# A change to a kernel

A Trainium2 kernel in Tile. Each change is traced through the code before it is run; then its result is given, and at the end why.

## The inputs

From the reference program:

~~~python
D_MODEL = 1024
BATCH = 1
SEQ = 1024
DEPTH = 1
MEM_LEN = 256
NORM_EPS = 1e-6
MASK_VALUE = -1e30
TINY = 1e-30
HG_HEADS = 4
HG_DK = 128
HG_DV = 128
HG_WIDTH = HG_HEADS * HG_DK
HG_VWIDTH = HG_HEADS * HG_DV
HG_CHUNK = 64
DA_HEADS = 4
DA_DK = 64
DA_DV = 2 * DA_DK
DA_WIDTH = DA_HEADS * 2 * DA_DK
DA_VWIDTH = DA_HEADS * DA_DV
Q_BLOCK = 128
ALIBI_MAX_BIAS = 8.0
RW_HEADS = 8
RW_HEAD = 64
RW_WIDTH = RW_HEADS * RW_HEAD
RW_DECAY_RANK = 64
RW_A_RANK = 64
RW_GATE_RANK = 128
RW_COLS = 3 * RW_WIDTH + RW_DECAY_RANK + RW_A_RANK + RW_GATE_RANK
RW_GN_EPS = 64e-5
RW_SPLITS = (RW_WIDTH, 2 * RW_WIDTH, 3 * RW_WIDTH, 3 * RW_WIDTH + RW_DECAY_RANK,
             3 * RW_WIDTH + RW_DECAY_RANK + RW_A_RANK)
N_BRANCH = 3
BRANCH_WIDTH = 512
OFF_HG_F = HG_WIDTH
OFF_HG_I = 2 * HG_WIDTH
OFF_HG_G = OFF_HG_I + HG_VWIDTH
OFF_DA_Q = OFF_HG_G + HG_VWIDTH
OFF_DA_K = OFF_DA_Q + DA_WIDTH
OFF_DA_V = OFF_DA_K + DA_WIDTH
OFF_RW = OFF_DA_V + DA_VWIDTH
XA_HEADS = 4
D_FF = 2816
~~~

The reference program's inputs, by name, type and shape:

~~~text
x: float32 [1, 1024, 1024]
mem: float32 [1, 256, 1024]
norm_mix_g: float32 [1, 1024]
w_in: float32 [1, 1024, 8448]
b_gate: float32 [1, 3072]
hgrn_lb_param: float32 [1, 512]
hgrn_norm_g: float32 [1, 512]
diff_lambda: float32 [1, 4, 64]
diff_subln_g: float32 [1, 128]
rwkv_mu: float32 [1, 1792]
rwkv_w0: float32 [1, 512]
rwkv_w_up: float32 [1, 64, 512]
rwkv_a0: float32 [1, 512]
rwkv_a_up: float32 [1, 64, 512]
rwkv_g_up: float32 [1, 128, 512]
rwkv_k_k: float32 [1, 512]
rwkv_k_a: float32 [1, 512]
rwkv_r_k: float32 [1, 8, 64]
rwkv_ln_g: float32 [1, 512]
rwkv_ln_b: float32 [1, 512]
w_branch: float32 [1, 3, 512, 1024]
w_out: float32 [1, 1024, 1024]
norm_xa_g: float32 [1, 1024]
norm_mem_g: float32 [1, 1024]
xa_wq: float32 [1, 1024, 1024]
xa_wkv: float32 [1, 1024, 2048]
xa_wo: float32 [1, 1024, 1024]
norm_ffn_g: float32 [1, 1024]
ffn_w_up: float32 [1, 1024, 5632]
ffn_conv_w: float32 [1, 3, 2816]
ffn_conv_b: float32 [1, 2816]
ffn_w_down: float32 [1, 2816, 1024]
final_norm_g: float32 [1024]
~~~

## The kernel

This version passes the check below. Parts that the changes do not touch are left out, as marked.

~~~python
import itertools
import math
from contextlib import ExitStack
import numpy as np
import concourse.bacc as _bacc
import concourse.bass as bass
import concourse.tile as tile
from concourse import mybir
from concourse.bass_utils import run_bass_kernel_spmd
F32 = mybir.dt.float32
F32R = mybir.dt.float32r
U8 = mybir.dt.uint8
# ... lines 13 to 17 left out
P = 128
S = 1024
DM = 1024
NK = 8
OFF_HG, OFF_DA, OFF_RW, OFF_GATE, N_IN = 0, 2048, 3584, 5376, 8448
D_FF = 2816
NFF = 22
N = dict(turn=5, up=5, g=7, ss=12, b=8, pa=8, m1=8, g1=12, pk=5, pr=4, R=5, TA=5, M=5, Y=5, c=2, out=7, code=72, cg=36,
# ... lines 26 to 77 left out
class K:
    def __init__(self, tc, I, ctx):
        self.tc, self.nc, self.I, self.ctx = tc, tc.nc, I, ctx
    def setup(self):
        nc, tc, I, ctx = self.nc, self.tc, self.I, self.ctx
        cp = self.cp = ctx.enter_context(tc.tile_pool(name="consts", bufs=1, side="right"))
# ... lines 84 to 101 left out
    def open_w(self, ctx):
        self.wp = ctx.enter_context(self.tc.tile_pool(name="w", bufs=2))
    def wsplit(self, src, pool=None):
        nc, wp = self.nc, pool or self.wp
        shape = list(src.shape)
        raw = (self.rawp or self.wp).tile(shape, F32, tag="raw", name="raw")
        nc.sync.dma_start(out=raw, in_=src)
        hi = wp.tile(shape, F32R, tag="whi", name="whi")
        lo = wp.tile(shape, F32R, tag="wlo", name="wlo")
        nc.scalar.copy(out=hi, in_=raw)
        self.nsplit = getattr(self, "nsplit", 0) + 1
        eng = nc.vector if self.nsplit % self.lo_dve == 0 else nc.gpsimd
        eng.tensor_tensor(out=lo, in0=raw, in1=hi.bitcast(F32), op=ALU.subtract)
        return hi, lo
    def job(self, src, evac, xhi, xlo, nk=NK, late=False):
        nc = self.nc
        hi, lo = self.wsplit(src)
        ps = self.dps.tile([P, 1024], F32, tag="d", name="ps_d")
        order = [(k, h) for h in range(2) for k in range(nk)] if late else [(k, h) for k in range(nk) for h in range(2)]
        for n, (k, h) in enumerate(order):
            o = ps[:, 512 * h:512 * h + 512]
            nc.tensor.matmul(o, lhsT=hi[:, k, :], rhs=xhi(k, h), start=(k == 0), stop=False)
            yield
            nc.tensor.matmul(o, lhsT=hi[:, k, :], rhs=xlo(k, h), start=False, stop=False)
            yield
            nc.tensor.matmul(o, lhsT=lo[:, k, :], rhs=xhi(k, h), start=False, stop=(k == nk - 1))
            if n == 2 * nk - 1:
                evac(ps)
# ... lines 130 to 135 left out
    stream = iter(())
    fed = 0
    def feed(self, n, after):
        with self.tc.issue_after(after.ins):
            for _ in range(n):
                next(self.stream, None)
        self.fed += n
    def upto(self, n):
        while self.fed < n:
            next(self.stream, None)
            self.fed += 1
    def fill(self, n):
        for _ in range(n):
            next(self.stream, None)
# ... lines 150 to 153 left out
    def make_hT(self, pool, xp):
        nc = self.nc
        self.hT = [[pool.tile([P, NK, 512], F32R, name=f"hT{p}{h}") for h in range(2)] for p in ("hi", "lo")]
# ... lines 157 to 172 left out
    def rwkv(self, o_dram, gate_jobs):
        nc, tc, I = self.nc, self.tc, self.I
        V, A, G, T = nc.vector, nc.scalar, nc.gpsimd, nc.tensor
        with ExitStack() as ctx:
            sp = ctx.enter_context(tc.tile_pool(name="rws", bufs=1))
            bp = ctx.enter_context(tc.tile_pool(name="rwb", bufs=1))
            dp = ctx.enter_context(tc.tile_pool(name="rwd", bufs=2, space=bass.MemoryType.DRAM))
            cps = ctx.enter_context(tc.tile_pool(name="rwc", bufs=2, space=PSUM))
            mask = sp.tile([P, P], F32, name="rwmask")
            nc.sync.dma_start(out=mask, in_=I["c_rwmask"])
            ones = sp.tile([P, 1], F32, name="ones")
            G.memset(ones, 1.0)
            ind = sp.tile([P, 2], F32, name="ind")
            nc.sync.dma_start(out=ind, in_=I["c_ind"])
            blk = sp.tile([P, P], F32, name="blk")
            nc.sync.dma_start(out=blk, in_=I["c_blk"])
            idd = sp.tile([P, 64], F32, name="idd")
            V.tensor_copy(out=idd[0:64, :], in_=self.ident[0:64, 0:64])
            V.tensor_copy(out=idd[64:128, :], in_=self.ident[64:128, 64:128])
            TT = sp.tile([P, 16, 64], F32, name="TT")
            G.memset(TT, 0.0)
            d = sp.tile([P, 38], F32, name="rwpar")
# ... lines 195 to 204 left out
            def tl(tag, shape=None, bufs=1, dt=F32):
                return bp.tile(shape or [P, S], dt, tag=tag, name=tag, bufs=bufs)
            def zjob(c0, mi, out):
                def evac(ps):
                    t1 = tl("t1", [P, S + 1])
                    V.memset(t1[:, 0:1], 0.0)
                    A.activation(out=t1[:, 1:], in_=ps, func=AF.Identity, scale=self.pc("rwkv_mu", mi))
                    V.scalar_tensor_tensor(out=out(), in0=ps, scalar=omu[:, mi:mi + 1], in1=t1[:, 0:S], op0=ALU.mult, op1=ALU.add)
                yield from self.job(self.w_in(OFF_RW + c0), evac, self.hhi, self.hlo)
# ... lines 214 to 216 left out
            nbank = itertools.count()
            def bank(nm):
                if next(nbank) % 2:
# ... lines 220 to 225 left out
            def turn(src, dst, g0=0, g1=2, n=None, scale=None):
                for g in range(g0, g1):
# ... lines 228 to 232 left out
                    for e in range(2):
                        for c2 in range(2):
# ... lines 235 to 240 left out
                            else:
                                A.copy(out=o, in_=ps4[hv[c2], :, e, :])
            wa_dram = dp.tile([2, 4, P, S], F32, name="wa_dram", bufs=1)
            g_dram = dp.tile([4, P, S], F32, name="g_dram", bufs=1)
# ... lines 245 to 250 left out
            def codes():
                wus = tl("AR", [P, 2, 2, 512], bufs=2, dt=F32R)
                wuh, wul = wus[:, 0], wus[:, 1]
                A.copy(out=wuh, in_=wu)
                V.tensor_tensor(out=wul, in0=wu, in1=wuh.bitcast(F32), op=ALU.subtract)
                wdad = tl("Y")
                zshift(1536, 12, wdad)
                A.activation(out=wdad[0:64, :], in_=wdad[0:64, :], func=AF.Tanh)
                xs = tl("E", [P, 2, S], dt=F32R)
                for j, (a, b) in enumerate(((hv[0], hv[1]), (hv[1], hv[0]))):
                    A.copy(out=xs[a, j, :], in_=wdad[a, :])
                    V.tensor_tensor(out=xs[b, j, :], in0=wdad[a, :], in1=xs[a, j, :].bitcast(F32), op=ALU.subtract)
# ... lines 263 to 274 left out
            def code_gates():
# ... lines 276 to 281 left out
                for p in range(4):
                    g_ = tl(("Y", "Vt")[p % 2])
                    for hs in halves:
# ... lines 285 to 287 left out
                        A.copy(out=g_[:, hs], in_=ps)
                    nc.sync.dma_start(out=g_dram[p], in_=g_)
            Z = [{} for _ in range(4)]
# ... lines 291 to 300 left out
            def pre_k(p):
                pp = slice(p, p + 1)
                W = Z[p]
                k_ = W["k"]
# ... lines 305 to 311 left out
                gam = W["gam"] = tl("gam", [P, 16, 65])
# ... lines 313 to 316 left out
                gC = W["gC"] = tl("gC", [P, 16], bufs=2)
# ... lines 318 to 320 left out
                AR = W["AR"] = tl("AR", [P, 2, 16, 64], bufs=2)
                V.scalar_tensor_tensor(out=AR[:, 0], in0=ch(k_), scalar=nkk[:, pp], in1=gam[:, :, 0:64], op0=ALU.mult, op1=ALU.mult)
                B, Kt = W["B"], W["K"] = tl("B", [P, 16, 64], bufs=2), tl("Kt", [P, 16, 64], bufs=2)
# ... lines 324 to 330 left out
                rc, rinv = W["rc"], W["rinv"] = tl("rc", [P, 8, 2], bufs=2), tl("rinv", [P, 16], bufs=2)
# ... lines 332 to 334 left out
                for e in range(2):
                    for c2 in range(2):
                        A.copy(out=rinv[hv[e], c2::2], in_=rc[hv[c2], :, e])
                A.activation(out=tha, in_=tha, func=AF.Identity, scale=hka[:, pp], bias=cka[:, pp])
                V.tensor_tensor(out=k_, in0=k_, in1=tha, op=ALU.mult)
                ma = mid_a(p, W)
                next(ma)
# ... lines 342 to 344 left out
            def pre_rv(p):
                W = Z[p]
                k_, r_, v_, gam, AR = (W[n] for n in ("k", "r", "v", "gam", "AR"))
                V.tensor_tensor(out=AR[:, 1], in0=ch(r_), in1=gam[:, :, 1:65], op=ALU.mult)
                V.scalar_tensor_tensor(out=r_, in0=r_, scalar=self.pc("rwkv_r_k", p), in1=k_, op0=ALU.mult, op1=ALU.mult)
                bonus = W["bonus"] = dp.tile([P, S], F32, tag="bonus", name="bonus")
# ... lines 351 to 357 left out
            def mid_a(p, W):
                AR, B, rinv = W["AR"], W["B"], W["rinv"]
# ... lines 360 to 373 left out
                D, Q, X = tl("thw", [64, 32, 32]), tl("tha", [64, 32, 32]), tl("tmpa", [64, 1024])
                nc.sync.dma_start(out=D, in_=scr.rearrange("e b c i t -> (e b c) i t"))
                nc.sync.dma_start(out=Q.rearrange("p i t -> p (i t)"), in_=I["c_eye32"].to_broadcast([64, 1024]))
                for i in range(31):
                    n, m = i + 1, 31 - i
                    x3 = X[:, 0:n * m].rearrange("p (a b) -> p a b", b=m)
# ... lines 380 to 399 left out
                self.feed(N["m1"], i)
                for a in (0, 64):
                    A.copy(out=M1[a + 32:a + 64], in_=ps3[a + 32:a + 64])
# ... lines 403 to 409 left out
                for a in (0, 64):
                    A.copy(out=TT[a:a + 32, :, 32:64], in_=ps3[a:a + 32])
            def mid_b(p, W):
                AR, B, Kt, v_, rc, rinv = (W[n] for n in ("AR", "B", "K", "v", "rc", "rinv"))
                Vt, Ktt = W["V"], W["Kt"] = tl("Vt", [P, 16, 64]), tl("Ktt", [P, 16, 64])
                E = W["E"] = tl("E", [P, 16, 320])
# ... lines 416 to 438 left out
            def mid_c(p, W):
                AR, E, Vt = (W[n] for n in ("AR", "E", "V"))
                ARc = AR.rearrange("p j c t -> p c j t")
                for g in range(2):
# ... lines 443 to 446 left out
                    A.copy(out=E[:, 8 * g:8 * g + 8, 192:256], in_=ps.rearrange("p (c t) -> p c t", t=64))
                for g in range(4):
# ... lines 449 to 452 left out
                    A.copy(out=E[:, 4 * g:4 * g + 4, 128:256], in_=ps.rearrange("p (j t) -> p j t", t=128))
# ... lines 454 to 460 left out
            def chain(p, W):
                AR, E, Vt, Ktt, gC = (W[n] for n in ("AR", "E", "V", "Kt", "gC"))
                S_ = W["Y"] = tl("Y", [P, 16, 64])
                def outputs(g):
# ... lines 465 to 471 left out
                    self.feed(N["Y"], i)
                    A.copy(out=S_[:, 8 * g:8 * g + 8, :], in_=ps.rearrange("p (c t) -> p c t", t=64))
# ... lines 474 to 484 left out
            def out(p, W):
                for g in range(2):
                    self.fill(N["out"])
                    Y = W["Y"][:, 8 * g:8 * g + 8, :]
                    hs = halves[g]
                    st, st2 = tl("gst", [P, 8]), tl("gst2", [P, 8])
                    V.tensor_reduce(out=st, in_=Y, op=ALU.add, axis=AX.X)
                    G.tensor_scalar(out=st, in0=st, scalar1=-1.0 / 64, scalar2=None, op0=ALU.mult)
                    V.tensor_tensor(out=Y, in0=Y, in1=st.unsqueeze(2).to_broadcast([P, 8, 64]), op=ALU.add)
                    yq = tl("o2", [P, 8, 64])
                    A.activation(out=yq, in_=Y, func=AF.Square)
                    V.tensor_reduce(out=st2, in_=yq, op=ALU.add, axis=AX.X)
                    G.tensor_scalar(out=st2, in0=st2, scalar1=1.0 / 64, scalar2=64e-5, op0=ALU.mult, op1=ALU.add)
                    G.tensor_tensor(out=st2, in0=st2, in1=self.mhalf[:, 0:8], op=ALU.pow)
                    V.tensor_tensor(out=Y, in0=Y, in1=st2.unsqueeze(2).to_broadcast([P, 8, 64]), op=ALU.mult)
                    bv = tl("o1", [P, 512])
                    nc.sync.dma_start(out=bv, in_=W["bonus"][:, hs])
                    o = tl("o2", [P, 512])
                    turn(Y, ch(o), g, g + 1)
# ... lines 504 to 514 left out
            next(co)
            run(zj(0, "k"))
            self.stream = itertools.chain(zj(0, "r"), zj(0, "v"))
# ... lines 518 to 521 left out
            next(pk)
# ... lines 523 to 525 left out
            self.stream = itertools.chain(zj(1, "k"), self.stream)
            self.fill(48)
            run(pk)
            for p in range(4):
                W = Z[p]
                mb = mid_b(p, W)
                next(mb)
                if p < 3:
# ... lines 534 to 536 left out
                    next(pk)
                    self.drain()
                    self.stream = itertools.chain(zj(p + 1, "r"), zj(p + 1, "v"), gates(GB))
                    self.fed = 0
                else:
                    self.stream = itertools.chain(self.stream, gates(GC))
                run(mb)
                mid_c(p, W)
                chain(p, W)
                if p < 3:
                    self.upto(96)
                    pre_rv(p + 1)
                    if p < 2:
                        self.stream = itertools.chain(zj(p + 2, "k"), self.stream)
                out(p, W)
# ... lines 552 to 555 left out
    def gate_jobs(self, pool, th_dram, js):
# ... lines 557 to 560 left out
        for j in js:
            def evac(ps, j=j):
                th = pool.tile([P, S], F32, tag="th", name="th", bufs=1)
                nc.scalar.activation(out=th, in_=ps, func=AF.Tanh, scale=0.5, bias=self.hb[:, j:j + 1])
                nc.sync.dma_start(out=th_dram[j], in_=th)
            yield from self.job(self.w_in(OFF_GATE + P * j), evac, self.hhi, self.hlo)
# ... lines 567 to 569 left out
    def diff_setup(self, sp, tp):
        nc, I = self.nc, self.I
        V, A, G, T = nc.vector, nc.scalar, nc.gpsimd, nc.tensor
# ... lines 573 to 576 left out
        G.tensor_tensor(out=l2, in0=lam[:, 0::2, :], in1=lam[:, 1::2, :], op=ALU.mult)
        ls = tp.tile([P, 2], F32, name="ls")
        V.tensor_reduce(out=ls, in_=l2, op=ALU.add, axis=AX.X)
        A.activation(out=ls, in_=ls, func=AF.Exp)
        self.nlam = sp.tile([P, 1], F32, name="nlam")
        V.tensor_tensor(out=self.nlam, in0=ls[:, 1:2], in1=ls[:, 0:1], op=ALU.subtract)
        V.tensor_scalar(out=self.nlam, in0=self.nlam, scalar1=-0.2, scalar2=None, op0=ALU.add)
        self.subg = sp.tile([P, 1], F32, name="subg")
        G.tensor_scalar(out=self.subg, in0=self.pc("diff_subln_g"), scalar1=0.8, scalar2=None, op0=ALU.mult)
    def diff_dense(self, bp, h):
        nc = self.nc
        V, A = nc.vector, nc.scalar
        hv = (slice(0, 64), slice(64, 128))
        def tl(tag, shape=None, dt=F32R):
            return bp.tile(shape or [P, S], dt, tag=tag, name=tag, bufs=1)
        def queries(ps):
            Q2 = self.da["Q2"] = tl("a_q", [P, 2, S])
            for c in range(2):
                A.activation(out=Q2[hv[c], c, :], in_=ps[hv[c]], func=AF.Copy, scale=0.125)
                V.scalar_tensor_tensor(out=Q2[hv[1 - c], c, :], in0=ps[hv[c]], scalar=0.125, in1=Q2[hv[c], c, :].bitcast(F32),
                                       op0=ALU.mult, op1=ALU.subtract)
        def keys(ps):
            K2, Kl = self.da["K2"], self.da["Kl"] = tl("a_k", [P, 2, S]), tl("a_kl", [P, 2, S])
            for c in range(2):
                for e in range(2):
                    A.copy(out=K2[hv[e], c, :], in_=ps[hv[c]])
                for e in range(2):
                    V.tensor_tensor(out=Kl[hv[e], c, :], in0=ps[hv[c]], in1=K2[hv[c], c, :].bitcast(F32), op=ALU.subtract)
        def values(ps):
            vT = self.da["vT"] = tl("a_vT", dt=F32)
            A.copy(out=vT, in_=ps)
# ... lines 608 to 610 left out
    def diff_head(self, bp, pps, h, o_dram):
        nc, I = self.nc, self.I
        V, A, G, T = nc.vector, nc.scalar, nc.gpsimd, nc.tensor
        hv = (slice(0, 64), slice(64, 128))
        Q2, K2, Kl, vT = (self.da[n] for n in ("Q2", "K2", "Kl", "vT"))
        def tl(tag, shape=None, bufs=1, dt=F32):
            return bp.tile(shape or [P, S], dt, tag=tag, name=tag, bufs=bufs)
# ... lines 618 to 620 left out
        for g in range(2):
# ... lines 622 to 624 left out
            A.copy(out=Vt[:, 4 * g:4 * g + 4, :], in_=ps.rearrange("p (j v) -> p j v", v=P))
        O = tl("a_O", [P, 8, P])
        for j in range(8):
# ... lines 628 to 643 left out
            if n > 512:
                V.tensor_reduce(out=nm, in_=mx, op=ALU.max, axis=AX.X)
# ... lines 646 to 656 left out
            for g in range(0, j + 1, 4):
# ... lines 658 to 662 left out
                A.copy(out=aT[:, g:g + m, :], in_=ps[:, 0:P * m].rearrange("p (i q) -> p i q", q=P))
# ... lines 664 to 669 left out
        A.activation(out=sq, in_=O.rearrange("p j v -> p (j v)"), func=AF.Square)
        ss = tl("a_ss", [P, 8])
        V.tensor_reduce(out=ss, in_=sq.rearrange("p (j v) -> p j v", v=P), op=ALU.add, axis=AX.X)
        G.tensor_scalar(out=ss, in0=ss, scalar1=1.0 / P, scalar2=1e-6, op0=ALU.mult, op1=ALU.add)
        G.tensor_tensor(out=ss, in0=ss, in1=self.mhalf[:, 0:8], op=ALU.pow)
        G.tensor_tensor(out=O, in0=O, in1=ss.unsqueeze(2).to_broadcast([P, 8, P]), op=ALU.mult)
# ... lines 676 to 682 left out
    def hgrn_setup(self, sp, tp):
        nc, I = self.nc, self.I
        V, A, G, T = nc.vector, nc.scalar, nc.gpsimd, nc.tensor
        p_ = self.pcs("hgrn_lb_param")
        e = tp.tile([P, 4], F32, name="lb_e")
        G.tensor_tensor(out=e, in0=p_, in1=p_, op=ALU.subtract)
        A.activation(out=e, in_=e, func=AF.Exp)
        r = tp.tile([P, 4], F32, name="lb_r")
        V.reciprocal(out=r, in_=e)
        V.tensor_tensor(out=e, in0=e, in1=r, op=ALU.mult)
        self.lb = sp.tile([P, 4], F32, name="lb")
        V.tensor_tensor(out=self.lb, in0=e, in1=e, op=ALU.subtract)
        self.olb = sp.tile([P, 4], F32, name="olb")
        V.tensor_scalar(out=self.olb, in0=self.lb, scalar1=-1.0, scalar2=1.0, op0=ALU.mult, op1=ALU.add)
        self.hgn = sp.tile([P, 4], F32, name="hgn")
        G.tensor_scalar(out=self.hgn, in0=self.pcs("hgrn_norm_g"), scalar1=0.5, scalar2=None, op0=ALU.mult)
        self.reset128 = sp.tile([P, S], BF16, name="reset128")
        G.memset(self.reset128, 1.0)
        G.memset(self.reset128[:, 0::128], 0.0)
        self.lvl = sp.tile([P, 8, P], U8, name="lvl")
        lvf = tp.tile([P, 8, P], F32, name="lvf")
        nc.sync.dma_start(out=lvf, in_=I["c_lvl"])
        V.tensor_copy(out=self.lvl, in_=lvf)
    def hgrn_dense(self, bp, h):
        nc = self.nc
        V, A = nc.vector, nc.scalar
        hh = slice(h, h + 1)
        def tl(tag):
            return bp.tile([P, S], F32, tag=tag, name=tag, bufs=1)
        def forget(ps):
# ... lines 713 to 720 left out
            V.tensor_tensor(out=b, in0=e, in1=L, op=ALU.subtract)
            V.tensor_scalar(out=b, in0=b, scalar1=math.log(1e-30), scalar2=None, op0=ALU.max)
            V.tensor_tensor_scan(out=b, data0=self.reset128, data1=b, initial=0.0, op0=ALU.mult, op1=ALU.add)
            V.tensor_tensor(out=k_, in0=x, in1=L, op=ALU.subtract)
# ... lines 725 to 730 left out
        def values(ps):
            vT = self.hg["vT"] = tl("h_x")
            A.copy(out=vT, in_=ps)
# ... lines 734 to 736 left out
    def hgrn_gate(self, bp, h):
        nc = self.nc
        def gate(ps):
            sg = self.hg["sg"] = bp.tile([P, S], F32, tag="h_ke", name="h_ke", bufs=1)
# ... lines 741 to 743 left out
    def hgrn_head(self, bp, pps, h, o_dram, stream):
        nc, I = self.nc, self.I
        V, A, G, T = nc.vector, nc.scalar, nc.gpsimd, nc.tensor
        hh = slice(h, h + 1)
        b, k_, q_, vT = (self.hg[n] for n in ("b", "k", "q", "vT"))
        def tl(tag, shape=None, bufs=1, dt=F32):
            return bp.tile(shape or [P, S], dt, tag=tag, name=tag, bufs=bufs)
        Vt = tl("h_V", [P, 8, P])
        for g in range(2):
# ... lines 753 to 755 left out
            A.copy(out=Vt[:, 4 * g:4 * g + 4, :], in_=ps.rearrange("p (j v) -> p j v", v=P))
        b3 = b.rearrange("p (c t) -> p c t", t=P)
        qe, ke, el = tl("h_qe"), tl("h_ke"), tl("h_el", [P, 8])
        A.activation(out=qe, in_=b, func=AF.Exp)
        V.tensor_copy(out=el, in_=qe[:, 127::128])
        G.tensor_tensor(out=qe, in0=qe, in1=q_, op=ALU.mult)
        G.tensor_tensor(out=ke.rearrange("p (c t) -> p c t", t=P), in0=b3[:, :, 127:128].to_broadcast([P, 8, P]), in1=b3, op=ALU.subtract)
        A.activation(out=ke, in_=ke, func=AF.Exp)
        V.tensor_tensor(out=ke, in0=ke, in1=k_, op=ALU.mult)
        kt = tl("h_L", [P, 8, P])
        for g in range(2):
# ... lines 767 to 769 left out
            A.copy(out=kt[:, 4 * g:4 * g + 4, :], in_=ps.rearrange("p (j v) -> p j v", v=P))
# ... lines 771 to 785 left out
        for li, hl in enumerate((64, 32, 16, 8, 4, 2, 1, 0)):
            if hl:
# ... lines 788 to 792 left out
                G.tensor_tensor(out=M4[:, :, 0, :], in0=mid, in1=b4[:, :, 0, :], op=ALU.subtract)
                G.tensor_tensor(out=M4[:, :, 1, :], in0=b4[:, :, 1, :], in1=mid, op=ALU.subtract)
# ... lines 795 to 839 left out
        A.activation(out=sq, in_=O.rearrange("p j v -> p (j v)"), func=AF.Square)
        ss = tl("h_ss", [P, 8])
        V.tensor_reduce(out=ss, in_=sq.rearrange("p (j v) -> p j v", v=P), op=ALU.add, axis=AX.X)
        G.tensor_scalar(out=ss, in0=ss, scalar1=1.0 / P, scalar2=1e-6, op0=ALU.mult, op1=ALU.add)
        G.tensor_tensor(out=ss, in0=ss, in1=self.mhalf[:, 0:8], op=ALU.pow)
        V.tensor_tensor(out=O, in0=O, in1=ss.unsqueeze(2).to_broadcast([P, 8, P]), op=ALU.mult)
# ... lines 846 to 855 left out
    def attn_mixers(self, o_da, o_hg, fill, tail):
        tc = self.tc
        with ExitStack() as ctx:
            sp = ctx.enter_context(tc.tile_pool(name="mxs", bufs=1))
            with tc.tile_pool(name="mxt", bufs=1) as tp:
                self.diff_setup(sp, tp)
                self.hgrn_setup(sp, tp)
# ... lines 863 to 868 left out
            for h in range(4):
                a, b = n + ND_AT[h], n + ND_AT[h] + NG_AT[h]
                self.stream = itertools.chain(self.hgrn_dense(hp, h), fill(range(n, a)))
                self.diff_head(ap, pps, h, o_da)
                self.drain()
                more = (self.diff_dense(ap, h + 1), fill(range(a, b))) if h < 3 else (fill(range(a, b)), tail)
                self.hgrn_head(hp, pps, h, o_hg, itertools.chain(self.hgrn_gate(hp, h), *more))
# ... lines 876 to 878 left out
    def memory(self, qk_dram, vo_dram, xp, side):
        nc, tc, I = self.nc, self.tc, self.I
        V, A, G, T = nc.vector, nc.scalar, nc.gpsimd, nc.tensor
        with ExitStack() as ctx:
            sp = ctx.enter_context(tc.tile_pool(name="mem", bufs=1))
            bp = ctx.enter_context(tc.tile_pool(name="memb", bufs=2))
            self.rawp = ctx.enter_context(tc.tile_pool(name="memr", bufs=4))
            wp = ctx.enter_context(tc.tile_pool(name="memw", bufs=3))
            kp = ctx.enter_context(tc.tile_pool(name="memp", bufs=2, space=PSUM))
            mT = [sp.tile([P, NK, 256], F32R, name=f"mT{n}") for n in ("hi", "lo")]
# ... lines 889 to 896 left out
            for h in range(4):
                kv = [bp.tile([P, 4, 256], F32R, tag=f"kv{n}", name=f"kv{n}") for n in ("hi", "lo")]
                for m in range(4):
                    hi, lo = self.wsplit(I["t_kv"][8 * (m // 2) + 2 * h + m % 2], wp)
                    ps = kp.tile([P, 512], F32, tag="kv", name="ps_kv")
                    o = ps[:, 0:256]
                    for k in range(NK):
                        T.matmul(o, lhsT=hi[:, k, :], rhs=mT[0][:, k, :], start=(k == 0), stop=False)
                        T.matmul(o, lhsT=hi[:, k, :], rhs=mT[1][:, k, :], start=False, stop=False)
                        T.matmul(o, lhsT=lo[:, k, :], rhs=mT[0][:, k, :], start=False, stop=(k == NK - 1))
                    A.copy(out=kv[0][:, m, :], in_=o)
                    V.tensor_tensor(out=kv[1][:, m, :], in0=o, in1=kv[0][:, m, :].bitcast(F32), op=ALU.subtract)
                    next(side, None)
                wt = [self.wsplit(I["t_wq"][256 * h + P * d:256 * h + P * d + P, :], wp) for d in range(2)]
# ... lines 911 to 926 left out
                for t in range(2):
# ... lines 928 to 937 left out
                    A.copy(out=vo, in_=ps)
                    nc.sync.dma_start(out=vo_dram[h, :, :, t, :].rearrange("c p n -> p c n"),
                                      in_=vo.rearrange("p (c n) -> p c n", n=512))
            for _ in side:
                pass
            self.rawp, self.lo_dve = None, 2
    def tokmajor(self, src, xt, evac):
        nc = self.nc
        for h, c in [(h, c) for h in range(2) for c in range(2)]:
# ... lines 947 to 952 left out
            for kq in range(4):
                hi, lo = self.wsplit(src[kq, c], self.w2 if kq % 2 else None)
                for i in range(4):
                    for k in (2 * kq, 2 * kq + 1):
                        xh, xl = (blk(xt[a][h], k // 4)[:, k % 4, P * i:P * i + P] for a in range(2))
                        for n, (x, w) in enumerate(((xh, hi), (xh, lo), (xl, hi))):
                            nc.tensor.matmul(ps[i], lhsT=x, rhs=w[:, k % 2, :], start=(k == 0 and n == 0), stop=(k == NK - 1 and n == 2))
                    if kq == 3:
                        evac(c, 4 * h + i, ps[i])
    def gain(self, pool, src, bufs=1):
# ... lines 963 to 988 left out
    def to_T(self, xn, T2, i, gs=(0, 1)):
        nc = self.nc
        ts = slice(P * (i % 4), P * (i % 4) + P)
        for g in gs:
# ... lines 993 to 996 left out
            hi, lo = (blk(T2[a][i // 4], g)[:, :, ts] for a in range(2))
            nc.scalar.copy(out=hi, in_=p3)
            nc.vector.tensor_tensor(out=lo, in0=p3, in1=hi.bitcast(F32), op=ALU.subtract)
    def halves(self, nm):
        return [[[self.quad(f"{nm}{p}{h}") for g in range(2)] for h in range(2)] for p in ("hi", "lo")]
    def quad(self, nm, dt=F32R, shape=(P, 4, 512)):
        return self.actp.tile(list(shape), dt, tag="act", name=nm)
    def branch(self, o, pool=None):
        nc = self.nc
        parts = ohi, olo = [], []
        for g in range(2):
            raw = None if pool else self.quad("oraw", F32, (P, 2, S))
            for t, nm in ((ohi, "ohi"), (olo, "olo")):
                t.append(pool.tile([P, 2, S], F32R, tag=f"{nm}{g}", name=nm) if pool else self.quad(nm, shape=(P, 2, S)))
            for k in range(2):
                x = self.wp.tile([P, S], F32, tag="raw", name="oraw") if pool else raw[:, k, :]
                nc.sync.dma_start(out=x, in_=o[2 * g + k])
                nc.scalar.copy(out=ohi[g][:, k, :], in_=x)
                nc.vector.tensor_tensor(out=olo[g][:, k, :], in0=x, in1=ohi[g][:, k, :].bitcast(F32), op=ALU.subtract)
        return parts
    def merge(self, n, th_dram, pool, parts, mT=None):
        nc, I = self.nc, self.I
        V, A, G = nc.vector, nc.scalar, nc.gpsimd
        first = not hasattr(self, "acc")
        if first:
            self.acc = [self.res.tile([P, S], F32, tag=f"r{m}", name="acc") for m in range(NK)]
        ohi, olo = parts
        for m, acc in enumerate(self.acc):
            th = pool.tile([P, S], F32, tag="mth", name="mth")
            nc.sync.dma_start(out=th, in_=th_dram[8 * n + m])
            def evac(ps, m=m, acc=acc, th=th):
# ... lines 1028 to 1032 left out
                if mT is not None:
                    for h in range(2):
                        a = acc[:, 512 * h:512 * h + 512]
                        hi, lo = (blk(mT[p][h], m // 4)[:, m % 4, :] for p in range(2))
                        A.activation(out=hi, in_=a, func=AF.Copy, scale=0.5)
                        V.scalar_tensor_tensor(out=lo, in0=a, scalar=0.5, in1=hi.bitcast(F32), op0=ALU.mult, op1=ALU.subtract)
            yield from self.job(I["t_br"][n, m], evac, lambda k, h: ohi[k // 2][:, k % 2, 512 * h:512 * h + 512],
                                lambda k, h: olo[k // 2][:, k % 2, 512 * h:512 * h + 512], nk=4)
    def trunk(self, mT, qk_dram, vo_dram, x2_dram, bp):
        nc, tc, I = self.nc, self.tc, self.I
        V, A, G, T = nc.vector, nc.scalar, nc.gpsimd, nc.tensor
        xr = []
        for i in range(8):
            xr.append(self.res.tile([P, DM], F32, tag=f"r{i}", name="xr"))
            nc.sync.dma_start(out=xr[i], in_=I["x"][0, P * i:P * i + P, :])
        def resid(nm, g, T2):
            def f(c, i, o):
                xs = xr[i][:, 512 * c:512 * c + 512]
                V.tensor_tensor(out=xs, in0=o, in1=xs, op=ALU.add)
                if c == 1:
                    xn = bp.tile([P, DM], F32, tag="xn", name="xn", bufs=2)
                    self.norm_g(bp, xr[i], g, xn)
                    self.to_T(xn, T2, i)
# ... lines 1056 to 1060 left out
        def soft(c, i, o):
            nm, z = (self.tiny.tile([P, 2], F32, tag=t, name=t, bufs=3) for t in ("s_nm", "s_z"))
            V.tensor_reduce(out=nm, in_=o.rearrange("p (h n) -> p h n", n=256), op=ALU.max, axis=AX.X)
# ... lines 1064 to 1077 left out
            hi, lo = (blk(pT[a][i // 4], c)[:, :, ts] for a in range(2))
            A.copy(out=hi, in_=p3)
            V.tensor_tensor(out=lo, in0=p3, in1=hi.bitcast(F32), op=ALU.subtract)
        self.tokmajor(qk_dram, h2, soft)
        g3 = self.gain(bp, I["norm_ffn_g"])
        X, xk, held = {}, [], []
        def form(n, x, i):
            if n not in X:
                X[n] = [self.quad(f"{n}{p}") for p in ("hi", "lo")]
# ... lines 1087 to 1091 left out
            hi, lo = (x[:, :, ts] for x in X[n])
            A.copy(out=hi, in_=p3)
            V.tensor_tensor(out=lo, in0=p3, in1=hi.bitcast(F32), op=ALU.subtract)
        def last(c, i, o):
            xs = xr[i][:, 512 * c:512 * c + 512]
# ... lines 1097 to 1099 left out
            nc.sync.dma_start(out=x2_dram[i], in_=xr[i])
            if i % 2 == 0 and i < 4:
                xk.append(self.quad("xk", F32, (P, 2, DM)))
            xn = xk[i // 2][:, i % 2, :] if i < 4 else self.res.tile([P, DM], F32, tag=f"r{i - 4}", name="xn")
            self.norm_g(bp, xr[i], g3, xn)
            x1, x2 = xn[:, 0:512], xn[:, 512:1024]
            if i < 4:
                form("B11", x1, i)
                form("B21", x2, i)
# ... lines 1109 to 1112 left out
            V.tensor_tensor(out=t1, in0=x1, in1=t1, op=ALU.subtract)
            V.tensor_tensor(out=t2, in0=x2, in1=t1, op=ALU.subtract)
            G.tensor_tensor(out=t4, in0=t4, in1=t2, op=ALU.subtract)
            G.tensor_tensor(out=x1, in0=x2, in1=x1, op=ALU.subtract)
            for n, x in (("T2", t2), ("T1", t1), ("T4", t4)):
# ... lines 1118 to 1120 left out
        for n in range(2):
            for i, *x in held:
                form(("T3", "B22")[n], x[n], i)
        return X
    def left(self, r1, r2, which, sp):
        nc = self.nc
        V, A, G = nc.vector, nc.scalar, nc.gpsimd
        q = {f"A{n}{k + 1}": r[:, 4 * k:4 * k + 4, :] for n, r in ((1, r1), (2, r2)) if r is not None for k in range(2)}
        sums = {"S1": ("A21", "A22", ALU.add), "S2": ("S1", "A11", ALU.subtract), "S3": ("A11", "A21", ALU.subtract),
                "S4": ("A12", "S2", ALU.subtract)}
        def get(n):
            if n not in q:
                a, b, op = sums[n]
                a, b = get(a), get(b)
                q[n] = sp.tile([P, 4, P], F32, tag=n, name=n, bufs=2 if n in ("S1", "S2") else 1)
                G.tensor_tensor(out=q[n], in0=a, in1=b, op=op)
            return q[n]
        for n in which:
            x = get(n)
            self.nform = getattr(self, "nform", 0) + 1
            f = self.wp.tile([P, 2, 4, P], F32R, tag=("whi", "wlo")[self.nform % 2], name="wf")
            A.copy(out=f[:, 0], in_=x)
            (V if self.nform % 2 else G).tensor_tensor(out=f[:, 1], in0=x, in1=f[:, 0].bitcast(F32), op=ALU.subtract)
            yield f
    def prod(self, ps, f, x, start, stop):
        n = 0
        for k in range(4):
            for a, b in ((0, 0), (0, 1), (1, 0)):
                self.nc.tensor.matmul(ps, lhsT=f[:, a, k, :], rhs=x[b][:, k, :], start=(start and n == 0), stop=(stop and n == 11),
                                      skip_group_check=not start)
                n += 1
    def ffn_up(self, X, act, sums, part, spill):
        nc, tc, I = self.nc, self.tc, self.I
        V, A, G, T = nc.vector, nc.scalar, nc.gpsimd, nc.tensor
        with tc.tile_pool(name="up", bufs=1) as sp:
            col = lambda j, f: self.pc("ffn_conv_w", NFF * j + f) if j < 3 else self.pc("ffn_conv_b", f)
            nraw = itertools.count()
            u = sp.tile([P, S + 2], F32, name="u")
            G.memset(u[:, 0:2], 0.0)
            ne = part.shape[1]
            def load(m, bufs=6):
                n = next(nraw) % bufs
                r = self.wp.tile([P, NK, P], F32, tag="raw", name="raw") if n < 2 else \
                    self.res.tile([P, NK, P], F32, tag=f"r{n + 6 - bufs}", name="raw")
                nc.sync.dma_start(out=r, in_=I["t_up"][m])
                return r
            def copy(nm, src):
                s1 = sp.tile([P, 512], F32, tag="s1", name=nm, bufs=3)
                A.copy(out=s1, in_=src)
                return s1
            def bank(f):
                return self.tps.tile([P, 512], F32, tag="t", name="ps_a") if f % 2 == 0 else \
                    self.dps.tile([P, 1024], F32, tag="d", name="ps_a")[:, 0:512]
            def ahead(f):
                forms, a = self.left(load(f, 4), None, ("A11", "A12"), sp), bank(f)
                self.prod(a, next(forms), X["B11"], True, True)
                nc.sync.dma_start(out=part[0, f], in_=copy("s1", a))
                yield
                self.prod(a, next(forms), X["B21"], False, True)
                c = spill.tile([P, 512], F32, tag="acr", name="c11")
                A.copy(out=c, in_=a)
                nc.sync.dma_start(out=part[1, f], in_=c)
                yield
            def pair(f, rs):
                forms = self.left(*rs, ("S2", "S3", "S1", "A22", "S4") if f < ne else ("A11", "S2", "S3", "S1", "A12", "A22", "S4"), sp)
                if f < ne:
                    s1 = sp.tile([P, 512], F32, tag="s1", name="s1", bufs=3)
                    nc.sync.dma_start(out=s1, in_=part[0, f])
                else:
                    a = self.tps.tile([P, 512], F32, tag="t", name="ps_a")
                    self.prod(a, next(forms), X["B11"], True, True)
                    s1 = copy("s1", a)
                if f < ne:
                    nc.sync.dma_start(out=u[:, 2:514], in_=part[1, f])
                vt = self.res.tile([P, S], F32, tag=f"r{6 + f % 2}", name="vt")
                b = self.mps.tile([P, 512], F32, tag="m", name="ps_b2")
                cd = self.dps.tile([P, 1024], F32, tag="d", name="ps_cd")
                c, d = cd[:, 0:512], cd[:, 512:1024]
                u2, u3 = (sp.tile([P, 512], F32, tag=t, name=t) for t in ("u2", "u3"))
                self.prod(b, next(forms), X["T2"], True, True)
                V.tensor_tensor(out=u2, in0=b, in1=s1, op=ALU.add)
                self.prod(c, next(forms), X["T3"], True, True)
                V.tensor_tensor(out=u3, in0=c, in1=u2, op=ALU.add)
                self.prod(d, next(forms), X["T1"], True, True)
                V.tensor_tensor(out=vt[:, 512:1024], in0=d, in1=u3, op=ALU.add)
                if f >= ne:
                    self.prod(a, next(forms), X["B21"], False, True)
                    A.copy(out=u[:, 2:514], in_=a)
                self.prod(c, next(forms), X["T4"], False, True)
                V.tensor_tensor(out=vt[:, 0:512], in0=c, in1=u2, op=ALU.add)
                self.prod(d, next(forms), X["B22"], False, True)
                V.tensor_tensor(out=u[:, 514:1026], in0=d, in1=u2, op=ALU.add)
                y = self.res.tile([P, S], F32, tag=f"r{f % 2}", name="y")
                A.activation(out=y, in_=u[:, 2:], func=AF.Identity, scale=col(2, f), bias=col(3, f))
                V.scalar_tensor_tensor(out=y, in0=u[:, 1:S + 1], scalar=col(1, f), in1=y, op0=ALU.mult, op1=ALU.add)
                V.scalar_tensor_tensor(out=y, in0=u[:, 0:S], scalar=col(0, f), in1=y, op0=ALU.mult, op1=ALU.add)
                A.activation(out=y, in_=y, func=AF.Silu)
                V.tensor_tensor(out=y, in0=y, in1=vt, op=ALU.mult)
                q = nc.gpsimd if f >= NFF - 2 else nc.sync
                if f % 2 == 0:
                    V.tensor_tensor(out=y[:, 512:1024], in0=y[:, 0:512], in1=y[:, 512:1024], op=ALU.subtract)
                    even.append(y)
# ... lines 1223 to 1230 stand in the diff
                    for n, x in enumerate((s2, s1, s4)):
                        q.dma_start(out=sums[n, f // 2], in_=x)
            even = []
            prev = None
            for f in range(ne):
                g = ahead(f)
                next(g)
                if prev is not None:
                    next(prev)
                prev = g
            next(prev)
            rs = [load(0), load(NFF)]
            for f in range(NFF):
                nx = [load(f + 1), load(NFF + f + 1)] if f + 1 < NFF else None
                pair(f, rs)
                rs = nx
    def ffn_down(self, act, sums, x2_dram, out, spill):
        nc, tc, I = self.nc, self.tc, self.I
        V, A, G, T = nc.vector, nc.scalar, nc.gpsimd, nc.tensor
        NJ = NFF // 2
        with tc.tile_pool(name="down", bufs=1) as sp:
            g4 = self.gain(sp, I["final_norm_g"].unsqueeze(0))
            fins = [sp.tile([P, DM], F32, name=f"fin{n}") for n in range(2)]
            sp.tile([P, 128], F32, name="room")
            lo, hi = slice(0, 512), slice(512, 1024)
            last = {}
            def behind(n, f):
                with tc.issue_after(last[n].ins) if n in last else ExitStack():
                    last[n] = f()
            left = {"A11": lambda j: act[2 * j, :, lo], "S3": lambda j: act[2 * j, :, hi], "A12": lambda j: act[2 * j + 1, :, lo],
                    "A22": lambda j: act[2 * j + 1, :, hi], "S2": lambda j: sums[0, j], "S1": lambda j: sums[1, j],
                    "S4": lambda j: sums[2, j]}
            sums_r = {"T3": (1, 3, 1, ALU.subtract), "T2": (1, 1, 0, ALU.add), "T1": (0, 3, 1, ALU.subtract), "T4": (2, 2, 1, ALU.subtract)}
            W, ns = [], itertools.count()
            def load(j, b):
                f, h = 2 * j + b // 2, b % 2
                behind("load", lambda: nc.sync.dma_start(out=W[j][:, b, :], in_=I["ffn_w_down"][0, P * f:P * f + P, 512 * h:512 * h + 512]))
# ... lines 1268 to 1292 stand in the diff
                    for h in held:
                        mm(ps, h, (t,), onto)
                    if evac:
                        evac(t, ps[t])
            def mm(ps, h, ts, onto):
                j, a, w = h
                for t in ts:
                    for n, (p, q) in enumerate(((0, 0), (0, 1), (1, 0))):
                        T.matmul(ps[t], lhsT=a[:, p, P * t:P * t + P], rhs=w[:, q, :], start=(not onto and j == 0 and n == 0),
                                 stop=(j == NJ - 1 and n == 2), skip_group_check=onto)
            def banks(n):
                if n:
                    d = [self.dps.tile([P, 1024], F32, tag="d", name="ps_dn") for _ in range(2)]
                    return [x[:, c] for x in d for c in (lo, hi)]
                return [p.tile([P, 512], F32, tag=t, name="ps_dn") for p, t in ((self.mps, "m"), (self.tps, "t")) for _ in range(2)]
            al = range(NJ)
            X, Y = banks(0), banks(1)
            for j in al:
# ... lines 1311 to 1317 stand in the diff
            for i in range(4):
                behind("load", lambda: nc.sync.dma_start(out=xr[i], in_=x2_dram[i]))
            m2 = self.tiny.tile([P, 4, 2], F32, tag="n_m2", name="m2")
            ms = [m2[:, t, :] for t in range(4)]
            def add(i, c, x):
                V.tensor_tensor(out=xr[i][:, c], in0=x, in1=xr[i][:, c], op=ALU.add)
            def c11(t, ps):
# ... lines 1325 to 1352 stand in the diff
    b.setup()
    dr = ctx.enter_context(tc.tile_pool(name="dram", bufs=1, space=bass.MemoryType.DRAM))
    o_dram = dr.tile([3, 4, P, S], F32, name="o_dram")
    th = dr.tile([24, P, S], F32, name="th_dram")
    qk = dr.tile([4, 2, P, 2, 512], F32, name="qk_dram")
    vo = dr.tile([4, 2, P, 2, 512], F32, name="vo_dram")
    b.tiny = ctx.enter_context(tc.tile_pool(name="tiny", bufs=1))
    b.tiny.tile([P, 8], F32, name="base")
    b.open_w(ctx)
    c1, c3 = ExitStack(), ExitStack()
    ctx.enter_context(tc.tile_pool(name="top", bufs=1, side="right")).tile([P, 16], F32, name="top")
    gp = c1.enter_context(tc.tile_pool(name="gp", bufs=1, side="right"))
    hp = c1.enter_context(tc.tile_pool(name="hT", bufs=1, side="right"))
    with tc.tile_pool(name="xin", bufs=1) as xp:
        b.memory(qk, vo, xp, b.make_hT(hp, xp))
    b.rwkv(o_dram[2], lambda js: b.gate_jobs(gp, th, js))
    def tail():
        c1.close()
        b.res = ctx.enter_context(tc.tile_pool(name="res", bufs=1, side="right"))
        mg = c3.enter_context(tc.tile_pool(name="mg", bufs=1, side="right"))
        yield from b.merge(2, th, mg, b.branch(o_dram[2], mg))
    b.attn_mixers(o_dram[1], o_dram[0], lambda n: b.gate_jobs(gp, th, n), tail())
    b.actp = ctx.enter_context(tc.tile_pool(name="act", bufs=14))
    p1 = b.branch(o_dram[1])
    b.drain()
    c3.close()
    p0 = b.branch(o_dram[0])
    with tc.tile_pool(name="mgt", bufs=2) as mg:
        for _ in b.merge(1, th, mg, p1):
            pass
        mT = b.halves("mT")
        for _ in b.merge(0, th, mg, p0, mT):
            pass
    x2 = dr.tile([8, P, DM], F32, name="x2_dram")
    act = dr.tile([NFF, P, S], F32, name="act_dram")
    with ExitStack() as c2:
        b.tps = c2.enter_context(tc.tile_pool(name="tps2", bufs=1, space=PSUM))
        b.w2 = c2.enter_context(tc.tile_pool(name="w2", bufs=2))
        bp = c2.enter_context(tc.tile_pool(name="trunk", bufs=1))
        b.lo_dve = 1
        X = b.trunk(mT, qk, vo, x2, bp)
        b.lo_dve = 2
    b.tps = ctx.enter_context(tc.tile_pool(name="tps", bufs=2, space=PSUM))
    part = dr.tile([2, 6, P, 512], F32, name="part_dram")
    spill = ctx.enter_context(tc.tile_pool(name="spill", bufs=4))
    sums = dr.tile([3, NFF // 2, P, 512], F32, name="sums_dram")
    b.ffn_up(X, act, sums, part, spill)
    b.ffn_down(act, sums, x2, O["out"], spill)
ARGS = ("x", "mem", "norm_mix_g", "w_in", "b_gate", "hgrn_lb_param", "hgrn_norm_g", "diff_lambda", "diff_subln_g", "rwkv_mu",
        "rwkv_w0", "rwkv_w_up", "rwkv_a0", "rwkv_a_up", "rwkv_g_up", "rwkv_k_k", "rwkv_k_a", "rwkv_r_k", "rwkv_ln_g", "rwkv_ln_b",
        "w_branch", "w_out", "norm_xa_g", "norm_mem_g", "xa_wq", "xa_wkv", "xa_wo", "norm_ffn_g", "ffn_w_up", "ffn_conv_w",
        "ffn_conv_b", "ffn_w_down", "final_norm_g")
NATURAL = ("x", "mem", "norm_mix_g", "norm_mem_g", "diff_lambda", "rwkv_w_up", "rwkv_a_up", "rwkv_g_up", "norm_xa_g", "xa_wo", "norm_ffn_g",
           "ffn_w_down", "final_norm_g")
def build(shapes):
    nc = _bacc.Bacc("TRN2", target_bir_lowering=False, num_devices=1)
    I = {n: nc.dram_tensor(n, list(s), mybir.dt.from_np(d), kind="ExternalInput").ap() for n, s, d in shapes}
    O = {"out": nc.dram_tensor("out_0_dram", [1, S, DM], F32, kind="ExternalOutput").ap()}
    with tile.TileContext(nc, schedule_with_timeline_sim=True) as tc:
        with ExitStack() as ctx:
            program(tc, I, O, ctx)
    if not nc.is_finalized():
        nc.finalize()
    return nc
def kernel(**inputs):
    ins = layout(inputs)
    nc = build([(n, a.shape, a.dtype) for n, a in ins.items()])
    r = run_bass_kernel_spmd(nc, [ins], core_ids=[0])
    return r.results[0]["out_0_dram"]
~~~

## The check

Each version is built for the chip and then run in the instruction-level simulator with its race detector on. The run must end, and the outputs must be finite and agree with the reference within bounds. A version can fail by a data race, a semaphore race, a deadlock, NaN or inf, wrong values, a read of memory that it has not written, or a refusal by the build. The simulator fills memory that was never written with NaN and refuses most reads of bytes that still belong to an earlier tile. Tile gives a tile its slot at its first write; tiles of one tag take their slots in the order in which the code first writes them, while other ready work may be reordered; a deadlock over slots is found when the kernel is built.

## Change 1, to the kernel above

~~~diff
--- before.py
+++ after.py
@@ -1223,8 +1223,11 @@
                 q.dma_start(out=act[f], in_=y)
                 if f % 2:
                     e = even.pop()
-                    s2, s1, s4 = (self.res.tile([P, S], F32, tag=f"r{2 + n}", name="asum")[:, 0:512] if f == NFF - 1 else
-                                  spill.tile([P, 512], F32, tag="acr", name="asum") for n in range(3))
+                    if f < NFF - 1:
+                        s2, s1, s4 = (spill.tile([P, 512], F32, tag="acr", name="asum") for n in range(3))
+                    else:
+                        t = [self.wp.tile([P, 2, 512], F32, tag="raw", name="asum") for n in range(2)]
+                        s2, s1, s4 = t[0][:, 0], t[0][:, 1], t[1][:, 0]
                     V.tensor_tensor(out=s2, in0=y[:, 512:1024], in1=e[:, 512:1024], op=ALU.subtract)
                     G.tensor_tensor(out=s4, in0=y[:, 0:512], in1=s2, op=ALU.subtract)
                     G.tensor_tensor(out=s1, in0=e[:, 0:512], in1=s2, op=ALU.add)
@@ -1268,25 +1271,30 @@
             def forms(l, r, j):
                 x = spill.tile([P, 512], F32, tag="acr", name="acr")
                 behind("load", lambda: nc.sync.dma_start(out=x, in_=left[l](j)))
-                if r in sums_r:
-                    o, a, b, op = sums_r[r]
-                    behind("V", lambda: V.tensor_tensor(out=W[j][:, o, :], in0=W[j][:, a, :], in1=W[j][:, b, :], op=op))
-                else:
-                    o = ("B11", "B12", "B21", "B22").index(r)
-                y = W[j][:, o, :]
-                w = sp.tile([P, 2, 512], F32R, tag="wd", name="wd", bufs=4)
-                a = self.wp.tile([P, 2, 512], F32R, tag=("whi", "wlo")[next(ns) % 2], name="ap")
+                y = W[j][:, sums_r[r][0] if r in sums_r else ("B11", "B12", "B21", "B22").index(r), :]
+                n = next(ns)
+                w = sp.tile([P, 2, 512], F32R, tag="wd", name="wd", bufs=4) if n >= NJ else \
+                    self.res.tile([P, 2, 512], F32R, tag=f"r{2 + n % 4}", name="wd")
+                a = self.wp.tile([P, 2, 512], F32R, tag=("whi", "wlo")[n % 2], name="ap")
                 for t, z in ((a, x), (w, y)):
                     A.copy(out=t[:, 0], in_=z)
                     behind("V", lambda: V.tensor_tensor(out=t[:, 1], in0=z, in1=t[:, 0].bitcast(F32), op=ALU.subtract))
                 return a, w
-            def product(ps, l, r, onto, fetch=(), tail=0, evac=None):
+            def rsum(r, j):
+                o, a, b, op = sums_r[r]
+                behind("V", lambda: V.tensor_tensor(out=W[j][:, o, :], in0=W[j][:, a, :], in1=W[j][:, b, :], op=op))
+            def product(ps, l, r, onto, fetch=(), tail=0, evac=None, rsums=None, side=()):
                 held = []
+                side = iter(side)
                 for j in range(NJ):
                     for d, b, js in fetch:
                         if j + d < NJ and j + d in js:
                             load(j + d, b)
+                    if rsums:
+                        rsum(rsums, j)
                     held.append((j, *forms(l, r, j)))
+                    for f in itertools.islice(side, 2):
+                        f()
                     if j < NJ - tail:
                         mm(ps, held.pop(), range(4), onto)
                 for t in range(4):
@@ -1311,7 +1319,7 @@
                 W.append(self.quad("wdr", F32, (P, 4, 512)))
             m1, m7 = self.quad("m1", F32), self.quad("m7", F32)
             product(X, "A11", "B11", False, ((0, 0, al), (-2, 1, range(5))), evac=lambda t, ps: A.copy(out=m1[:, t, :], in_=ps))
-            product(Y, "S3", "T3", False, ((0, 3, al), (0, 1, range(5, NJ))), evac=lambda t, ps: A.copy(out=m7[:, t, :], in_=ps))
+            product(Y, "S3", "T3", False, ((0, 3, al), (0, 1, range(5, NJ))), evac=lambda t, ps: A.copy(out=m7[:, t, :], in_=ps), rsums="T3")
             xr = []
             for i in range(8):
                 xr.append(self.res.tile([P, DM], F32, tag=f"r{i}", name="xr"))
@@ -1325,28 +1333,29 @@
                 add(t, lo, ps)
                 y = fins[t % 2]
                 A.activation(out=y[:, lo], in_=xr[t][:, lo], func=AF.Square, accum_out=ms[t][:, 0:1])
-            product(X, "A12", "B21", True, ((0, 2, al),), evac=c11)
+            product(X, "A12", "B21", True, ((0, 2, al),), evac=c11, rsums="T2")
             for i in range(4, 8):
                 behind("load", lambda: nc.sync.dma_start(out=xr[i], in_=x2_dram[i]))
-            def u23(t, ps):
+            def u3(t, ps):
                 V.tensor_tensor(out=m1[:, t, :], in0=ps, in1=m1[:, t, :], op=ALU.add)
-                G.tensor_tensor(out=m7[:, t, :], in0=m1[:, t, :], in1=m7[:, t, :], op=ALU.subtract)
-                G.tensor_tensor(out=xr[t][:, hi], in0=m7[:, t, :], in1=xr[t][:, hi], op=ALU.add)
-                for c in (hi, lo):
-                    G.tensor_tensor(out=xr[4 + t][:, c], in0=m1[:, t, :], in1=xr[4 + t][:, c], op=ALU.add)
-            product(Y, "S2", "T2", True, evac=u23)
+            def op(o, a, b, op=ALU.add):
+                behind("V", lambda: V.tensor_tensor(out=o, in0=a, in1=b, op=op))
+            rows = [lambda t=t, c=c: op(xr[4 + t][:, c], m1[:, t, :], xr[4 + t][:, c]) for c in (hi, lo) for t in range(4)]
+            rows += [lambda t=t: op(m7[:, t, :], m1[:, t, :], m7[:, t, :], ALU.subtract) for t in range(4)]
+            last_rows = [lambda t=t: op(xr[t][:, hi], m7[:, t, :], xr[t][:, hi]) for t in range(4)]
+            product(Y, "S2", "T2", True, evac=u3, rsums="T1")
             X, Y = banks(0), banks(1)
-            product(X, "S1", "T1", False, evac=lambda t, ps: add(4 + t, hi, ps))
+            product(X, "S1", "T1", False, evac=lambda t, ps: add(4 + t, hi, ps), side=rows)
             def c21(t, ps):
                 add(4 + t, lo, ps)
                 y = fins[t % 2]
                 self.norm_out(sp, xr[4 + t], g4, y, out[0, P * (4 + t):P * (4 + t) + P, :])
-            product(Y, "A22", "T4", False, evac=c21)
+            product(Y, "A22", "T4", False, evac=c21, rsums="T4")
             def c12(t, ps):
                 add(t, hi, ps)
                 y = fins[t % 2]
                 self.norm_out(sp, xr[t], g4, y, out[0, P * t:P * t + P, :], ms[t])
-            product(X, "S4", "B22", True, tail=4, evac=c12)
+            product(X, "S4", "B22", True, tail=4, evac=c12, side=last_rows)
 def program(tc, I, O, ctx):
     nc = tc.nc
     b = K(tc, I, ctx)
~~~

### Trace

1. Hunks in order.
 - `ffn_up`, `f == NFF - 1`: `s2, s1, s4` move from `res` tags r2 to r4 into two `wp` tiles of tag "raw" ([P,2,512] F32).
 - `forms`: the sum on `W[j]` leaves for `rsum`; `w` comes from `res` tags r2 to r5 while `n < NJ`, and from `sp` tag "wd" afterwards.
 - `product`: new arguments `rsums` and `side`.
 - S3·T3 gets `rsums="T3"`, A12·B21 gets "T2", S2·T2 gets "T1", A22·T4 gets "T4".
 - `u23` becomes `u3`; the GpSimd updates become VectorE `rows` (run in S1·T1) and `last_rows` (run in S4·B22).

2. Raw slots in `ffn_up`. `open_w` gives `bufs=2`. `load` counts with `nraw`: six `ahead` calls take 0 to 5; pair f takes 6+2f and 7+2f, modulo 6. f=0 gives 0,1 (raw); f=1 gives 2,3 (r2,r3); f=2 gives 4,5 (r4,r5); f=19 gives 44,45, so 2,3; f=20 gives 46,47, so 4,5; f=21 gives 48,49, so 0,1, both raw slots. The two new "raw" tiles therefore wait for the last pair's own inputs. Could that wait close on itself? The readers of `rs` are the seven forms of `left`, all drawn by `next(forms)` up to `self.prod(d, next(forms), X["B22"], False, True)`, before `y`. Their copies, subtractions and GpSimd sums need nothing from `s2`. For f=21 `nx` is None, so no load queues for the tag in between. The wait closes.

3. Bytes and first writes. [P,2,512] F32 is 4096 bytes per partition, as is [P,NK,P]. `t[0]` is first written by the `s2` subtraction and `t[1]` by `s4`, in creation order. `s1` goes to `t[0][:, 1]`, disjoint from `s2`. `t[1][:, 1]` is never written, but only `t[1][:, 0]` is read, by the DMA of shape [P,512] into `sums[n, 10]`. No unwritten read.

4. `w` in `res`. n runs 0 to 10 in the first product: tags r2,r3,r4,r5,r2,…,r4 for n=10. Each has one slot (`bufs=1`), four in rotation as with "wd". n=4 on r2 waits for n=0's matmuls, which are issued at j=0 because `tail=0`. Those need X banks from tags "m" and "t", free once `ffn_up` has read them. Size is again 4096 bytes. Earlier owners: r2,r3 from f=19 and r4,r5 from f=20; their readers precede.
 Later owners are `xr[2..5]`, first written by the `x2_dram` loads: `xr[0..3]` after product 2, `xr[4..7]` after product 3. Both follow all eleven `w` writes in code order, and matmuls of product 1 need no `xr`. The rotation and the handover both close.
 From n=11 on, "wd" has four slots of its own.

5. Is anything read under a wrong element type? `w` is F32R, written by `A.copy(out=t[:, 0], in_=z)` and the V subtraction into `t[:, 1]`, and read as F32R by `mm`. Both halves are written before use.

6. The weight sums, by slots of `W[j]` (0=B11, 1=B12, 2=B21, 3=B22).
 - Product 1 reads slot 0. Slot 1 of j=0..4 loads at trips 2 to 6 through `(-2, 1, range(5))`.
 - Product 2, trip j: loads slot 3 (and slot 1 for j≥5), then `rsum("T3")`: slot 1 = B22−B12, then the forms read slot 1. The fetch loop stands above `rsum`, so the load precedes for j=0, 5 and 10.
 - Product 3: loads slot 2; `rsum("T2")`: slot 1 = T3+B11. Could this overwrite T3 too soon? All T3 forms were written in product 2, and they copy T3 into `w`; the matmuls read only `w`. The forms here read slot 2.
 - Product 4: `rsum("T1")`: slot 0 = B22−T2, while the forms read slot 1 = T2. B11's last reader was the T2 sum.
 - Product 5 reads slot 0 = T1, complete for j=0..10.
 - Product 6: `rsum("T4")`: slot 2 = B21−T2, then the forms read slot 2. Slot 1 still holds T2.
 - Product 7 reads slot 3, never overwritten.
 `y` takes `sums_r[r][0]`, which is 1,1,0,2 for T3,T2,T1,T4. Every value is the one the old order gave.

7. The output sums. After product 4, Y holds M7+M6, and `u3` makes m1 = M1+M6+M7. `rows` has 12 entries: eight add m1 into `xr[4..7]`, hi for t=0..3, then lo; four make m7 = m1−m7 = M1+M6. `islice(side, 2)` runs two per trip: j=0 hi t=0,1; j=1 hi t=2,3; j=2,3 lo; j=4,5 the m7 entries. All 12 are spent by j=5 of 11. `last_rows` spends four at j=0,1 of product 7. `c21` runs after product 6 and normalises `xr[4+t]`, by then with m1 in both halves, M5 in hi, and its own M4 term in lo. `c12` adds M5+M3 to `xr[t][:, hi]` after `last_rows`. No term is lost or doubled.

8. Names. The lambdas bind `t=t, c=c`. The function `op` has a parameter `op`; inside it the lambda passes the ALU code, while the row lambdas find the function. `rsum`'s `op` is local to it. `behind` calls its function at once, so loop variables are current. In `forms`, `n` is local and `n % 2` alternates whi and wlo as before.

9. Can the "V" chain lock? At product 5, j=0, two form subtractions come first, then a row needing `m1[:, 0]`. That needs `u3`, which needs PE to finish product 4 through j=10. Those forms stand earlier in the chain, and `u3` is not queued behind later members. The row also needs `xr[4]`, whose load stands before product 4's loads and waits for r4's product 1 reader. Product 5's X needs the old X, last read by `c11`. Every edge points back. In product 7 the rows need m7 from product 5 and `xr[0..3]`.
 With `tail=4`, trips 7 to 10 hold four `w` and two each of whi and wlo, exactly the slots available.

10. Engine legality. The moved operations are VectorE `tensor_tensor` on SBUF operands, all starting at partition 0. The Trainium skill warns of a hang when two SBUF inputs start in different quadrants; here both start in the same one. `u3` has a single PSUM input, within the one-PSUM-input rule. GpSimd touches only SBUF in `s4` and `s1`.

11. Space. No new tag appears, tile sizes match their tags, and "wd" keeps four buffers. The "act" tag holds 11 W tiles plus m1 and m7, 13 of 14.

12. Weighing. No fault was found. The riskiest new access is `w` in r2 to r5, just before `xr` takes those tags; it closes because all eleven writes precede the `x2_dram` loads and their matmuls depend on nothing later. Next is the early T2 sum over T3, closed by product 2's forms having copied T3 out. The forecast is a pass, with residual doubt only in scheduling that the code does not show.

Verdict before the run: it passes the check (chance of passing: 90 in 100).

### Result

The version passed the check. It also gave the right result on a Trainium2 chip.

## Why change 1 passed

A near version read memory that it had not written, or went out of bounds:

~~~text
RuntimeError: Attempt to read data for sbuf tensor wdr_17575 (id: 1873) accessed memory that's potentially conflicting with
  - B11lo_13795 (line 1003, 
~~~

From that version to this one:

~~~diff
--- before.py
+++ after.py
@@ -1288,9 +1288,9 @@
                 side = iter(side)
                 for j in range(NJ):
-                    if rsums:
-                        rsum(rsums, j)
                     for d, b, js in fetch:
                         if j + d < NJ and j + d in js:
                             load(j + d, b)
+                    if rsums:
+                        rsum(rsums, j)
                     held.append((j, *forms(l, r, j)))
                     for f in itertools.islice(side, 2):
~~~

The change most easily breaks at the first weight sum. `rsum("T3", j)` computes slot 1 of `W[j]` from slot 3 minus slot 1 (`"T3": (1, 3, 1, ALU.subtract)`). In the product that passes `rsums="T3"`, slot 3 is loaded only by `(0, 3, al)`, at distance 0, so in the same trip that uses it. Slot 1 is loaded ahead for j = 0 to 4, by `(-2, 1, range(5))` in the first product, and in the same trip for j = 5 to 10. What keeps this right is that the `fetch` loop stands above `if rsums:`, so `load` has written the slots before the sum reads them.

The near version put `rsum` above the `fetch` loop. Its message names a read of a `wdr` tile that may still conflict with `B11lo`. `W[j]` and the `X` quads share tag "act", so the unloaded bytes can still be an earlier tile's. The likely pair is `rsum` reading `W[j][:, 3, :]` at j = 0 and the old `B11lo` bytes; the message is cut off and does not print the reading instruction.

The rule, that such a read is refused, comes from the stated check and the message; the order of loads comes from the code. T2, T1 and T4 are not exposed: their operands are written in earlier products.

The trace in hindsight. The forecast was right. Step 6 decided it: "The fetch loop stands above `rsum`, so the load precedes for j=0, 5 and 10", exactly the order that the near version reverses. Step 12 ranked the `res` slots as riskiest instead, but the closing line is in step 6.

The pass settles the trace's open doubts for this build: the handover of the r2 to r5 slots to `xr`, the "V" chain of step 9 and the last "raw" slots of step 2. The chip run separately gave the right result. Step 12's remaining doubt rested on scheduling that the printed code does not show.

To carry over. When a sum over loaded weight slots is moved out of the form step into the product loop, check for each operand slot which trip loads it. A distance-0 load must stand above the sum in the same trip.
